# Two-layer multi-branch mixer network with modulated norms and gated feed-forward blocks

A Trainium2 kernel in Tile, and a series of changes to it. Each change is traced through the code, then its result is given.

The kernel carries four 128-token row tiles through feed-forward blocks and two mixer layers whose branches are attention, a state-space lane and a long convolution. Many matmul operands are split into a high and a low F32R part, and `mm3` sums three products per term in PSUM, where `psa` and `psy` hold four slots each. A start phase loads the first modulation weights, accumulates `pm` on the tensor engine and turns the normalised rows. Generators such as `mod_steps` and `hyena_filters` are advanced a step at a time inside other loops, so that their work fills gaps. The tensor engine keeps code order under `manual_schedule`; on the other engines data dependences, slot waits and the `after` edges set the order.

## The inputs

The reference program's inputs, by name, type and shape:

~~~text
x: float32 [1, 256, 1024]
c: float32 [1, 1024]
ctx: float32 [1, 256, 1024]
c_ctx: float32 [1024]
w_mod: float32 [2, 1024, 9216]
b_mod: float32 [2, 9216]
norm_g: float32 [2, 6, 1024]
ffn_w_in: float32 [2, 2, 1024, 5632]
ffn_w_out: float32 [2, 2, 2816, 1024]
w_in: float32 [2, 1024, 8256]
mla_g_q: float32 [2, 256]
mla_g_kv: float32 [2, 256]
mla_w_uq: float32 [2, 256, 4, 192]
mla_w_ukv: float32 [2, 256, 4, 256]
na_rpb: float32 [2, 8, 15, 31]
hy_conv_w: float32 [2, 3, 1536]
hy_conv_b: float32 [2, 1536]
hy_bias: float32 [2, 512]
hy_w1: float32 [2, 33, 64]
hy_b1: float32 [2, 64]
hy_freq1: float32 [2, 64]
hy_w2: float32 [2, 64, 64]
hy_b2: float32 [2, 64]
hy_freq2: float32 [2, 64]
hy_w3: float32 [2, 64, 1024]
s5_lam_re: float32 [2, 2, 32, 64]
s5_lam_im: float32 [2, 2, 32, 64]
s5_log_dt: float32 [2, 2, 32]
s5_b_re: float32 [2, 2, 32, 64, 16]
s5_b_im: float32 [2, 2, 32, 64, 16]
s5_c_re: float32 [2, 2, 32, 16, 64]
s5_c_im: float32 [2, 2, 32, 16, 64]
s5_d: float32 [2, 512]
s5_w_glu: float32 [2, 512, 1024]
s5_b_glu: float32 [2, 1024]
w_branch: float32 [2, 4, 512, 1024]
w_out: float32 [2, 1024, 1024]
~~~

## The kernel

This version passes the check below. Parts that the changes do not touch are left out, as marked.

~~~python
import math
from contextlib import ExitStack
import numpy as np
import concourse.bass as bass
import concourse.tile as tile
from concourse import mybir
from concourse.masks import make_identity
F32 = mybir.dt.float32
F32R = mybir.dt.float32r
BF16 = mybir.dt.bfloat16
AF = mybir.ActivationFunctionType
ALU = mybir.AluOpType
AX = mybir.AxisListType
P = 128
D = 1024
KT = 8
L = 2
NF = 22
NTOK = 512
EPS = 1e-6
EBASE = float(np.float32(np.e))
RMS_D = 32.0
Z_CKV, Z_KR, Z_NK, Z_U, Z_CQ, Z_NQ, Z_HY, Z_GATE = 0, 2, 3, 7, 11, 13, 17, 29
def _rope_swap():
    i = np.arange(64).reshape(2, 2, 16)
    return i[:, ::-1, :].reshape(64)
# ... lines 27 to 64 left out
NFIN = 6
RAW0 = 8
def layout(i):
# ... lines 68 to 91 left out
    cuts = np.cumsum([0, 256, 64, 512, 512, 512, 256, 512, 1536, 4096])
    part = lambda a: w[:, :, cuts[a] : cuts[a + 1]]
    kr = part(1)
    fm = np.concatenate(
# ... lines 96 to 115 left out
    def sp(a):
        return a.reshape(L, 2, 2, 8, 2, 64).transpose(4, 5, 0, 3, 1, 2).reshape(P, 64)
    dt = np.broadcast_to(i["s5_log_dt"][..., None], (L, 2, 32, 64))
    o["s5p"] = np.stack([sp(i["s5_lam_re"]), sp(i["s5_lam_im"]), sp(dt)], 1)
    def bp(a):
        return a.reshape(L, 2, 2, 8, 2, 64, 16).transpose(0, 3, 4, 5, 1, 2, 6)
    def cp(a):
        return a.reshape(L, 2, 2, 8, 2, 16, 64).transpose(0, 3, 4, 6, 1, 2, 5)
# ... lines 124 to 134 left out
def build(tc, A):
    nc = tc.nc
    V, S, G, T = nc.vector, nc.scalar, nc.gpsimd, nc.tensor
    st = ExitStack()
    PS = bass.MemoryType.PSUM
    def pool(stack, name, bufs=1, space=None, side=None):
        if space is None:
            return stack.enter_context(tc.tile_pool(name=name, bufs=bufs, side=side, reuse_waits="tile"))
        return stack.enter_context(tc.tile_pool(name=name, bufs=bufs, space=space))
    def dma(o, i):
        return nc.sync.dma_start(o, i)
    def after(*ins):
        stack = ExitStack()
        for i in ins:
            stack.enter_context(tc.issue_after(i.ins))
        return stack
    with st, tc.manual_schedule(engines={mybir.EngineType.PE}):
        cp = pool(st, "cp")
        hp = pool(st, "hp")
        wp = pool(st, "wp", 3)
        rp = pool(st, "rp", 4)
        sp = pool(st, "sp", 2)
        psa = pool(st, "psa", 4, PS)
        psy = pool(st, "psy", 4, PS)
        dp = pool(st, "dp", 1, bass.MemoryType.DRAM)
        ident = cp.tile([P, P], F32, name="ident")
        make_identity(nc, ident)
        mhalf = cp.tile([P, 4], F32, name="mhalf")
        V.memset(mhalf, -0.5)
        ones = cp.tile([P, 1], F32, name="ones")
        V.memset(ones, 1.0)
        xd = [dp.tile([P, D], F32, name=f"xd{t}") for t in range(4)]
        actd = [dp.tile([1, D], F32, name=f"actd{s}") for s in range(2)]
        def cmul(E, o_r, o_i, ar, ai, br, bi, tmp):
            E.tensor_tensor(o_r, ar, br, op=ALU.mult)
            E.tensor_tensor(tmp, ai, bi, op=ALU.mult)
            E.tensor_tensor(o_r, o_r, tmp, op=ALU.subtract)
            E.tensor_tensor(o_i, ar, bi, op=ALU.mult)
            E.tensor_tensor(tmp, ai, br, op=ALU.mult)
            E.tensor_tensor(o_i, o_i, tmp, op=ALU.add)
        def wchunk(src, shape, place=None):
            w = rp.tile(shape, F32, tag="raw", name="raw")
            dma(w, src)
            wh = place() if place else wp.tile(shape, F32R, tag="wh", name="wh")
            wl = place() if place else wp.tile(shape, F32R, tag="wl", name="wl")
            S.activation(wh, w, AF.Copy)
            V.tensor_tensor(wl, w, wh.bitcast(F32), op=ALU.subtract)
            return wh, wl
        def mm3(out, terms):
            n = len(terms)
            for i, (lh, ll, rh, rl) in enumerate(terms):
                T.matmul(out, lhsT=lh, rhs=rh, start=i == 0, stop=False)
                T.matmul(out, lhsT=lh, rhs=rl, start=False, stop=False)
                T.matmul(out, lhsT=ll, rhs=rh, start=False, stop=i == n - 1)
        def split(hi, lo, src, scale=1.0):
            S.activation(hi, src, AF.Copy, scale=scale)
            if scale == 1.0:
                V.tensor_tensor(lo, src, hi.bitcast(F32), op=ALU.subtract)
            else:
                V.scalar_tensor_tensor(lo, src, scale, hi.bitcast(F32), op0=ALU.mult, op1=ALU.subtract)
        mark = {}
        def rstd(ss0, ss1, n, w=1):
            v = sp.tile([P, 4], F32, tag="v", name="v", bufs=4)
            r = sp.tile([P, 4], F32, tag="r", name="r", bufs=4)
            if ss1 is None:
                V.tensor_scalar(v[:, :w], ss0, n * EPS, None, op0=ALU.add)
            else:
                V.scalar_tensor_tensor(v[:, :w], ss0, n * EPS, ss1, op0=ALU.add, op1=ALU.add)
            mark["pool"] = G.tensor_tensor(r[:, :w], v[:, :w], mhalf[:, :w], op=ALU.pow)
            return r
        md = [cp.tile([P, 2, 72], F32, name=f"md{l}") for l in range(L)]
        ngt = [cp.tile([P, 6, KT], F32, name=f"ng{l}") for l in range(L)]
        bmt = [cp.tile([P, 72], F32, name=f"bm{l}") for l in range(L)]
# ... lines 208 to 210 left out
        def mod_steps(l, js, act, raw=None):
            if callable(act):
                act = act()
            for j in js:
                ss = [1] if l == 1 and j >= 5 else [0, 1]
                for k in range(KT):
                    w = raw() if raw else rp.tile([P, D], F32, tag="raw", name="raw")
                    dma(w, A["wmod"][l, j, k])
                    c = j * KT + k
                    if 0 in ss or k % 2 == 0:
                        jk = sp.tile([P, D], BF16, tag="sq", name="jk", bufs=1)
                        V.scalar_tensor_tensor(
                            jk, w, 0.5, act[1], op0=ALU.mult, op1=ALU.mult, accum_out=md[l][:, 1, c : c + 1]
                        )
                    if 0 in ss or k % 2:
                        s = ss[0]
                        G.tensor_tensor(w, w, act[s], op=ALU.mult)
                        S.activation(w, w, AF.Copy, scale=0.5, accum_out=md[l][:, s, c : c + 1])
                    if k == KT - 1:
                        for s in ss:
                            m = md[l][:, s, j * KT : (j + 1) * KT]
                            V.tensor_tensor(m, m, bmt[l][:, j * KT : (j + 1) * KT], op=ALU.add)
                    yield
        def pre_coeff(l, base, gi, streams):
            a = cp.tile([P, 2, KT], F32, tag="pa", name="pa", bufs=2)
            for s in streams:
                V.scalar_tensor_tensor(
                    a[:, s], md[l][:, s, (base + 1) * KT : (base + 2) * KT], 1.0, ngt[l][:, gi], op0=ALU.add, op1=ALU.mult
                )
                V.tensor_scalar(a[:, s], a[:, s], RMS_D, None, op0=ALU.mult)
            return lambda s, k: (a[:, s, k : k + 1], md[l][:, s, base * KT + k : base * KT + k + 1])
        def gate_rows(l, base, gi, fac, streams):
            gr = cp.tile([P, 2, D], F32, tag="grow", name="grow", bufs=1)
            gc = cp.tile([P, 2, KT], F32, tag="gc", name="gc", bufs=2)
            for s in streams:
                V.scalar_tensor_tensor(
                    gc[:, s], md[l][:, s, (base + 2) * KT : (base + 3) * KT], fac * RMS_D, ngt[l][:, gi], op0=ALU.mult, op1=ALU.mult
                )
                for hf in range(2):
                    ps = psy.tile([P, 512], F32, tag="py", name="psg")
                    for j in range(4):
                        T.matmul(
                            ps[:, j * P : (j + 1) * P],
                            lhsT=gc[:, s, hf * 4 + j : hf * 4 + j + 1].to_broadcast([P, P]),
                            rhs=ident,
                            start=True,
                            stop=True,
                        )
                    S.activation(gr[:, s, hf * 512 : (hf + 1) * 512], ps, AF.Copy)
            return gr
        def new_h():
            hh = hp.tile([P, KT, NTOK], F32R, tag="hh", name="hh")
            hl = hp.tile([P, KT, NTOK], F32R, tag="hl", name="hl")
            return hh, hl
        def sumsq(ss, j, src):
            jk = sp.tile([P, D], BF16, tag="sq", name="sq", bufs=1)
            S.activation(jk[:, :512], src, AF.Square, accum_out=ss[:, j : j + 1])
        def norm_rows(xr, ss):
            r = rstd(ss[:, 0:1], ss[:, 1:2], D)
            xn = [sp.tile([P, 512], F32, tag="xn", name="xn", bufs=4) for _ in range(2)]
            V.tensor_scalar(xn[0], xr[:, :512], r[:, :1], None, op0=ALU.mult)
            S.activation(xn[1], xr[:, 512:], AF.Copy, scale=r[:, :1])
            return xn
        def norm_turn(xn):
            pts = [psa.tile([P, 512], F32, tag="pa", name="pt"), psy.tile([P, 512], F32, tag="py", name="pt")]
            for hf in range(2):
                for j in range(4):
                    T.transpose(pts[hf][:, j * P : (j + 1) * P], xn[hf][:, j * P : (j + 1) * P], ident)
            return pts
        def norm_cols(pts, t, coeff, h):
# ... lines 281 to 283 left out
            for hf in range(2):
                h3 = sp.tile([P, 4, P], F32, tag="h3", name="h3")
# ... lines 286 to 295 left out
                else:
                    mark["act"] = S.activation(hh[:, ks, c], h3, AF.Copy)
                mark["dve"] = V.tensor_tensor(hl[:, ks, c], h3, hh[:, ks, c].bitcast(F32), op=ALU.subtract)
        def boundary(m, ys, xr, nxt):
            s, gr = m // 2, nxt["gr"]
            ss = sp.tile([P, 2], F32, tag="ss2", name="ss2", bufs=4)
            tt = []
            for d in range(2):
                sumsq(ss, d, ys[d])
                tt.append(sp.tile([P, 512], F32, tag="t", name="tt"))
                V.tensor_tensor(tt[d], ys[d], gr[:, s, d * 512 : (d + 1) * 512], op=ALU.mult)
            r = rstd(ss[:, 0:1], ss[:, 1:2], D)
            s2 = sp.tile([P, 2], F32, tag="ss2", name="ss3", bufs=4)
            for d in range(2):
                dd = slice(d * 512, (d + 1) * 512)
                V.scalar_tensor_tensor(xr[:, dd], tt[d], r[:, :1], xr[:, dd], op0=ALU.mult, op1=ALU.add)
                if nxt["out"] is None:
                    sumsq(s2, d, xr[:, dd])
            if nxt["out"] is not None:
                dma(nxt["out"][m - 2], xr)
                return None
            xn = norm_rows(xr, s2)
            if m in nxt["keep"]:
                dma(xd[m], xr)
            def turn():
                norm_cols(norm_turn(xn), m, nxt["coeff"], nxt["h"])
            return turn
        def outproj(lhs, nk, wa, wb, toks, nxt, xpool2, place, step=lambda: None):
            na = (nk - NFIN) // 2
            ys = {}
            def om(m, d, kt, rh, rl):
                lh, ll = lhs(kt, m)
                o = ys[m][d]
                T.matmul(o, lhsT=lh, rhs=rh, start=kt == 0, stop=False)
                T.matmul(o, lhsT=lh, rhs=rl, start=False, stop=False)
                T.matmul(o, lhsT=ll, rhs=rh, start=False, stop=kt == nk - 1)
            for m in toks:
                ys[m] = [None, None]
            for d in range(2):
                for m in toks:
                    pl, tg = (psy, "py") if d == 0 else (psa, "pa")
                    ys[m][d] = pl.tile([P, 512], F32, tag=tg, name="y")
                for c in range(na):
# ... lines 339 to 343 left out
            W = [wchunk(wb[c], [P, D], place) for c in range(NFIN)]
            turns = []
            for i, m in enumerate(toks):
                xr = (xpool2() if i < 2 else xp).tile([P, D], F32, tag="xr", name="xr", bufs=2)
                dma(xr, nxt["src"][m])
                for d in range(2):
                    dd = slice(d * 512, (d + 1) * 512)
                    for c in range(NFIN):
                        om(m, d, nk - NFIN + c, W[c][0][:, dd], W[c][1][:, dd])
                    if i >= 2 and d == 0:
                        turns[i - 2]()
                turns.append(boundary(m, ys[m], xr, nxt))
            if nxt["out"] is not None:
                return []
            if len(toks) == 2:
# ... lines 359 to 362 left out
        LAT, CTX = slice(256, 512), slice(0, 256)
        def front(units, late):
            units[0](LAT)
            late[0]()
            units[1](LAT)
            late[1]()
            units[2](LAT)
            for u in units:
                u(CTX)
        def ffn(l, i, h, late, toks, nxt, gp, step, rows, fill):
            hh, hl = h
            g = []
            cs_all = slice(min(toks) * P, NTOK)
            def unit(f, ab):
                box = []
                def run(cs):
                    if not box:
                        box.append(wchunk(A["fin"][l, i, f, ab], [P, KT, P]))
                        box.append(psa.tile([P, 512], F32, tag="pa", name="pin"))
                    (wh, wl), ps = box
                    c = cs or cs_all
                    mm3(ps[:, c], [(wh[:, k], wl[:, k], hh[:, k, c], hl[:, k, c]) for k in range(KT)])
                    return ps
                return run
            def gate(f, ps):
                t = sp.tile([P, 512], F32, tag="t", name="t")
                S.activation(t[:, cs_all], ps[0][:, cs_all], AF.Tanh, scale=0.5)
                V.scalar_tensor_tensor(t[:, cs_all], t[:, cs_all], 1.0, ps[0][:, cs_all], op0=ALU.add, op1=ALU.mult)
                V.scalar_tensor_tensor(t[:, cs_all], t[:, cs_all], 0.5, ps[1][:, cs_all], op0=ALU.mult, op1=ALU.mult)
                gg = gp(f // 8).tile([P, 2, 512], F32R, tag="gg", name="gg", bufs=min(8, NF - f // 8 * 8))
                split(gg[:, 0, cs_all], gg[:, 1, cs_all], t[:, cs_all])
                g.append((gg[:, 0], gg[:, 1]))
            for f in range(NF):
                u = [unit(f, ab) for ab in range(2)]
                if late and f == 0:
                    u2 = [unit(1, ab) for ab in range(2)]
                    pss = []
                    def keep(v):
                        def run(cs):
                            ps = v(cs)
                            if cs is CTX:
                                pss.append(ps)
                                if len(pss) == 2:
                                    gate(0, pss)
                        return run
                    front([keep(u[0]), keep(u[1]), keep(u2[0])], late)
                elif late and f == 1:
                    gate(1, [pss[2], u2[1](None)])
                else:
                    gate(f, [v(None) for v in u])
                step()
                if f == NF - 3:
                    nxt["gr"] = rows()
            def lhs(kt, m):
                ms = slice(m * P, (m + 1) * P)
                return g[kt][0][:, ms], g[kt][1][:, ms]
            n_ = [0]
            def place():
                n_[0] += 1
                return gp((n_[0] - 1) // 8).tile([P, 2, 512], F32R, tag="gg", name="wf", bufs=8).rearrange("p a b -> p (a b)")
            fill()
            return outproj(lhs, NF, A["foa"][l, i], A["fob"][l, i], toks, nxt, lambda: gp(3), place, step)
        xp = pool(st, "xp", 2)
        xsrc = [A["ctx"][0], A["ctx"][1], A["x"][0], A["x"][1]]
        TALL = [2, 3, 0, 1]
        TLAT = [2, 3]
        def act_load():
            a = [xp.tile([P, D], F32, tag="xr", name="act") for _ in range(2)]
            for s in range(2):
                dma(a[s], actd[s].to_broadcast([P, D]))
            return a
        s5d = [dp.tile([P, 32, S5_TAB], F32, name=f"s5d{l}") for l in range(L)]
        Hd = [dp.tile([P, 4, 512], F32, name=f"Hd{l}") for l in range(L)]
        def stepper(gens, n, skip=0):
            todo = [g for g in gens]
            state = {"left": n, "count": sum(c for _, c in todo), "skip": skip}
            def step():
                if state["skip"]:
                    state["skip"] -= 1
                    return
                k = -(-state["count"] // max(state["left"], 1))
                state["left"] -= 1
                for _ in range(k):
                    while todo:
                        try:
                            next(todo[0][0])
                            state["count"] -= 1
                            break
                        except StopIteration:
                            todo.pop(0)
            return step
        class Gates:
            def __init__(self, stack, name, before=None):
                self.stack, self.name, self.before, self.pools = stack, name, before or {}, []
            def __call__(self, i):
                while len(self.pools) <= i:
                    n = len(self.pools)
                    if n in self.before:
                        self.before[n]()
                    self.pools.append(pool(self.stack, f"gp{self.name}{n}"))
                return self.pools[i]
        with ExitStack() as fs:
            with ExitStack() as s0:
                tp = pool(s0, "start")
                act = [tp.tile([P, D], F32, name=f"act{s}") for s in range(2)]
                acf = tp.tile([P, 2, KT], F32, name="acf")
                dma(acf, A["ccf"])
                acg = tp.tile([P, 2, KT], F32, name="acg")
                S.activation(acg, acf, AF.Tanh, scale=0.5)
                V.scalar_tensor_tensor(acf, acg, 1.0, acf, op0=ALU.add, op1=ALU.mult)
                for s in range(2):
                    for hf in range(2):
                        ps = psa.tile([P, 512], F32, tag="pa", name="psr")
# ... lines 476 to 486 left out
                for t in TALL:
                    xs0[t] = tp.tile([P, D], F32, name=f"x0_{t}")
                raw0 = lambda: tp.tile([P, D], F32, tag="raw0", name="raw0", bufs=RAW0)
                ms0 = mod_steps(0, [0], act, raw0)
                pm = [psy.tile([P, 512], F32, tag="py", name="pm1") for _ in range(2)]
                def rows0(t, load=True):
                    if load:
                        dma(xs0[t], xsrc[t])
                    ss = sp.tile([P, 2], F32, tag="ss2", name="ss2", bufs=4)
                    for d in range(2):
                        sumsq(ss, d, xs0[t][:, d * 512 : (d + 1) * 512])
                    xn0[t] = norm_rows(xs0[t], ss)
                for k in range(KT):
                    next(ms0)
                    w = raw0()
                    mark["sp"] = dma(w, A["wm1"][k])
                    for d in range(2):
                        T.matmul(
                            pm[d][0:2], lhsT=acf[:, :, k], rhs=w[:, d * 512 : (d + 1) * 512], start=k == 0, stop=k == KT - 1
                        )
                    if k in (1, 3):
                        rows0(TALL[k // 2])
                    if k in (5, 6):
                        pt0[TALL[k - 5]] = norm_turn(xn0[TALL[k - 5]])
                row = tp.tile([2, D], F32, name="mrow")
                for d in range(2):
                    S.activation(row[:, d * 512 : (d + 1) * 512], pm[d][0:2], AF.Copy, scale=0.5)
                pmt = psy.tile([P, 512], F32, tag="py", name="pmt")
# ... lines 515 to 521 left out
                for t in TLAT:
                    norm_cols(pt0[t], t, co, h)
                late = []
                with after(mark["sp"]):
                    for t in TALL[2:]:
                        dma(xs0[t], xsrc[t])
                for t in TALL[2:]:
                    with after(mark["act"], mark["dve"]):
                        rows0(t, False)
                    late.append(lambda t=t: norm_cols(norm_turn(xn0[t]), t, co, h))
            nxt = {}
            gp = Gates(fs, "A")
            gp(0)
            with ExitStack() as s1:
                tp5 = pool(s1, "s5s")
                with tc.high_priority(offset=-300), after(mark["sp"], mark["pool"], mark["dve"]):
                    setup_s5(tc, A, s5d, tp5, dma, cmul)
            gp(1)
            hs = ExitStack()
            hyp = hs.enter_context(tc.tile_pool(name="hym", bufs=1, reuse_waits="tile"))
            def close_hy():
                for _ in hyg:
                    pass
                hs.close()
            gp.before[2] = close_hy
            hyg = hyena_filters(tc, A, hyp, psy, Hd, dma)
            def fill0():
                nxt.update(src=xsrc, out=None, keep=TALL, coeff=pre_coeff(0, 3, 2, [0, 1]), h=new_h())
            acts = []
            def acts0():
                if not acts:
                    with after(mark["sp"]):
                        acts.extend(act_load())
                return acts
            st0 = stepper([(mod_steps(0, [2, 3, 4], acts0), 24), (mod_steps(0, [5, 6, 7, 8], acts0), 32)], 33, 5)
            def step0():
                st0()
                with after(mark["sp"], mark["dve"]):
                    next(hyg, None)
            late = ffn(0, 0, h, late, TALL, nxt, gp, step0, lambda: gate_rows(0, 0, 1, 0.5, [0, 1]), fill0)
            h = nxt["h"]
        E = dict(locals())
        for l in range(L):
            last = l == L - 1
            toks = TLAT if last else TALL
            streams = [1] if last else [0, 1]
            nx = dict(src=xd, out=None, keep=toks)
            late = mixer(E, l, h, late, toks, streams, nx)
            h = nx["h"]
            with ExitStack() as fs:
                gp = Gates(fs, f"B{l}")
                if last:
                    n3 = dict(src=xd, out=A["out"], keep=[])
                    ffn(l, 1, h, late, toks, n3, gp, lambda: None, lambda: gate_rows(l, 6, 5, 0.5, streams), lambda: None)
                else:
                    n3 = dict(src=xd, out=None, keep=TALL)
                    def fill1():
                        n3.update(coeff=pre_coeff(1, 0, 0, [0, 1]), h=new_h())
                    st1 = stepper([(mod_steps(1, [0, 1, 2, 3, 4], act_load), 40)], 32, 2)
                    late = ffn(l, 1, h, late, toks, n3, gp, st1, lambda: gate_rows(l, 6, 5, 0.5, streams), fill1)
                    h = n3["h"]
            if not last:
                with ExitStack() as fs:
                    gp = Gates(fs, "C")
                    n4 = dict(src=xd, out=None, keep=TLAT)
                    def fill2():
                        n4.update(coeff=pre_coeff(1, 3, 2, [0, 1]), h=new_h())
                    st2 = stepper([(mod_steps(1, [5, 6, 7, 8], act_load), 32)], 32, 2)
                    late = ffn(1, 0, h, late, TALL, n4, gp, st2, lambda: gate_rows(1, 0, 1, 0.5, [0, 1]), fill2)
                    h = n4["h"]
def sincos(V, sp, name, shape, ang, out_s, out_cm1):
    n = sp.tile(shape, F32, tag=name + "n", name="scn", bufs=1)
    q = sp.tile(shape, F32, tag=name + "q", name="scq", bufs=1)
    z = sp.tile(shape, F32, tag=name + "z", name="scz", bufs=1)
# ... lines 596 to 622 left out
def hyena_filters(tc, A, hp, psy, Hd, dma):
    nc = tc.nc
    V, S, T = nc.vector, nc.scalar, nc.tensor
    zft = hp.tile([33, 256], F32, name="zft")
    dma(zft, A["zft"])
    dft = hp.tile([P, 2, 2, 256], F32, name="dft0")
    dma(dft, A["dftf"])
    dec = hp.tile([P, 2, 512], F32, name="dec0")
    dma(dec, A["decay"])
    for l in range(L):
        hv = hp.tile([64, 4], F32, tag="hv", name="hv")
        dma(hv, A["hv"][l])
        w1 = hp.tile([33, 64], F32, tag="w1", name="w1")
        dma(w1, A["hw1"][l])
        w2 = hp.tile([64, 64], F32, tag="w2", name="w2")
        dma(w2, A["hw2"][l])
        w3 = hp.tile([64, D], F32, tag="w3", name="w3")
        dma(w3, A["hw3"][l])
        hyd = hp.tile([1, 512], F32, tag="hyd", name="hyd")
# ... lines 642 to 645 left out
        for i, w in enumerate((w1, w2)):
            ps = psy.tile([P, 512], F32, tag="py", name="psm")
            T.matmul(ps[:64, :256], lhsT=w, rhs=cur, start=True, stop=True)
            a = hp.tile([64, 256], F32, tag="a", name="a")
            n = hp.tile([64, 256], F32, tag="n", name="n")
# ... lines 651 to 655 left out
            cur = hp.tile([64, 256], F32, tag="cur", name="cur")
            S.activation(cur, a, AF.Sin)
            yield
            yield
        fsd = []
        for nt in range(2):
            f12 = []
            for j in range(2):
                ps = psy.tile([P, 512], F32, tag="py", name="psm")
                T.matmul(ps, lhsT=cur[:, nt * P : (nt + 1) * P], rhs=w3[:, j * 512 : (j + 1) * 512], start=True, stop=True)
                f = hp.tile([P, 512], F32, tag="f12", name="f12", bufs=2)
                V.tensor_tensor(f, ps, dec[:, nt], op=ALU.mult)
                f12.append(f)
            su = hp.tile([P, 512], F32, tag="su", name="su", bufs=4)
# ... lines 670 to 672 left out
            df = hp.tile([P, 512], F32, tag="su", name="df", bufs=4)
# ... lines 674 to 676 left out
        for ri in range(2):
            for kt in range(2):
                ps = psy.tile([P, 512], F32, tag="py", name="psm")
# ... lines 680 to 683 left out
                H = hp.tile([P, 512], F32, tag="f12", name="H", bufs=2)
                S.activation(H, ps, AF.Copy)
                dma(Hd[l][:, ri * 2 + kt], H)
            yield
S5_TAB = 69
def s5_views(t):
    v = {"wr": t[:, :, 0:8], "wi": t[:, :, 8:16], "vr": t[:, :, 16:25], "vi": t[:, :, 25:34]}
    for i, k in enumerate(("p1r", "p1i", "p8r", "p8i")):
        v[k] = t[:, :, 34 + 8 * i : 42 + 8 * i]
    v.update(kr=t[:, :, 66], ki=t[:, :, 67], r8=t[:, :, 68])
    return v
def setup_s5(tc, A, s5d, tp, dma, cmul):
    nc = tc.nc
    V, S, G = nc.vector, nc.scalar, nc.gpsimd
    C = L * 32
    tab = tp.tile([P, C, S5_TAB], F32, name="s5tab")
    t5 = s5_views(tab)
    kr, ki, r8 = (t5[k] for k in ("kr", "ki", "r8"))
    pw = [tp.tile([P, C, 9], F32, name=f"s5pw{i}") for i in range(2)]
    tl = lambda n: tp.tile([P, C], F32, name="s5s_" + n)
    prm = tp.tile([P, 3, C], F32, name="s5s_prm")
# ... lines 705 to 740 left out
    def powers(tr, ti, zr, zi, n):
# ... lines 742 to 745 left out
        tmp = tp.tile([P, C, 4], F32, tag="s5pt", name="s5pt")
        cr, ci = zr, zi
        for w in (2, 4, 8):
            nr = tp.tile([P, C], F32, tag="s5nr", name="s5nr", bufs=2)
            ni = tp.tile([P, C], F32, tag="s5ni", name="s5ni", bufs=2)
            cmul(V, nr, ni, cr, ci, cr, ci, tmp[:, :, 0])
            cr, ci = nr, ni
            if w < 8:
                bc = lambda x: x.unsqueeze(2).to_broadcast([P, C, w])
                cmul(V, tr[:, :, w : 2 * w], ti[:, :, w : 2 * w], tr[:, :, :w], ti[:, :, :w], bc(cr), bc(ci), tmp[:, :, :w])
            elif n > 8:
# ... lines 757 to 769 left out
    def phases(key):
        for i, c in enumerate("ri"):
            f = pw[i].rearrange("p (a d e) k -> p d a e k", d=2, e=2)
            w = t5[key + c].rearrange("p (a d e) k -> p d a e k", d=2, e=2)
            for e in range(2):
                V.tensor_copy(w[:, 0, :, e], f[:, 0, :, e, 0:8])
                V.tensor_copy(w[:, 1, :, e], f[:, 1, :, e, 7::-1])
# ... lines 777 to 779 left out
    for _ in range(3):
        nr = tp.tile([P, C], F32, tag="s5nr", name="s5nr", bufs=2)
        ni = tp.tile([P, C], F32, tag="s5ni", name="s5ni", bufs=2)
# ... lines 783 to 797 left out
    def __init__(self, gen):
        self.gen, self.at, self.cond, self.done = gen, 0.0, None, False
class Loom:
    def __init__(self):
        self.now = 0.0
    def run(self, lanes, fill=()):
# ... lines 804 to 806 left out
        while not all(x.done for x in lanes):
            live = [x for x in every if not x.done and (x.cond is None or x.cond())]
            ready = [x for x in live if x.at <= self.now]
            x = ready[0] if ready else min(live, key=lambda y: y.at)
            self.now = max(self.now, x.at)
            try:
                r = next(x.gen)
            except StopIteration:
                x.done = True
# ... lines 816 to 818 left out
def mixer(E, l, h, late, toks, streams, nx):
    tc, A = E["tc"], E["A"]
    nc = tc.nc
    V, S, G, T = nc.vector, nc.scalar, nc.gpsimd, nc.tensor
    pool, dma = E["pool"], E["dma"]
    cp, sp, dp, psa, psy = E["cp"], E["sp"], E["dp"], E["psa"], E["psy"]
    wchunk, mm3, split, rstd, cmul = E["wchunk"], E["mm3"], E["split"], E["rstd"], E["cmul"]
    ident, ones, mhalf = E["ident"], E["ones"], E["mhalf"]
    hh, hl = h
    lo = min(toks) * P
    NA = slice(lo, NTOK)
    FULL = slice(0, NTOK)
    nf = 1.0 if lo == 0 else 0.5
    UNIT = 5120.0
    loom = Loom()
    def pa():
        return psa.tile([P, 512], F32, tag="pa", name="pm")
    def py():
        return psy.tile([P, 512], F32, tag="py", name="pn")
    def zunit(ti, full=False):
        box = []
        def run(cs=None):
            if not box:
                box.append(wchunk(A["winf"][l, ti], [P, KT, P]))
                box.append(pa())
            W, ps = box
            c = cs or (FULL if full else NA)
# ... lines 846 to 848 left out
    def zfm(ti, full=False):
        return zunit(ti, full)()
    def fine(o, terms, cs):
        n = len(terms)
        for i, (lh, ll, rh, rl) in enumerate(terms):
            T.matmul(o, lhsT=lh, rhs=rh, start=i == 0, stop=False)
            T.matmul(o, lhsT=lh, rhs=rl, start=False, stop=False)
            T.matmul(o, lhsT=ll, rhs=rh, start=False, stop=i == n - 1)
            if i % 2 == 1 and i < n - 1:
                yield UNIT / 4 * (1.0 if cs.stop - cs.start == NTOK else 0.5), 0
    def zfine(ti, cs):
        W = wchunk(A["winf"][l, ti], [P, KT, P])
        ps = pa()
        yield from fine(ps[:, cs], [(W[0][:, k], W[1][:, k], hh[:, k, cs], hl[:, k, cs]) for k in range(KT)], cs)
        return ps
    ms = ExitStack()
    with ms:
        mp = pool(ms, f"mp{l}")
        acc = [None] * KT
        done = set()
        def brt():
            return (
                mp.tile([P, NTOK], F32R, tag="brh", name="brh", bufs=8),
                mp.tile([P, NTOK], F32R, tag="brl", name="brl", bufs=8),
            )
        early = []
        def gates_early(n):
            for j in range(KT):
                ps = yield from zfine(Z_GATE + n * 8 + j, NA)
                tg = acc[j][:, 0:lo]
                S.activation(tg, ps[:, NA], AF.Tanh, scale=0.5)
                early.append(tg)
                yield UNIT / 4 * nf, 0
        def merge(n, br):
            for jp in range(4):
                tgs = []
                for jj in range(2):
# ... lines 886 to 889 left out
                    tg = mp.tile([P, NTOK], F32, tag="tg", name="tg", bufs=2)
# ... lines 891 to 894 left out
                for jj in range(2):
                    j, tg = jp * 2 + jj, tgs[jj]
                    pp = pa()
                    js = slice(jj * P, (jj + 1) * P)
                    yield from fine(
                        pp[:, NA], [(wb[0][:, k, js], wb[1][:, k, js], br[k][0][:, NA], br[k][1][:, NA]) for k in range(4)], NA
                    )
                    if acc[j] is None:
                        acc[j] = mp.tile([P, NTOK], F32, tag="acc", name="acc", bufs=KT)
# ... lines 904 to 912 left out
        ud = dp.tile([P, 32, 64], F32, name=f"ud{l}")
        def fill_lane():
            udv = ud.rearrange("(s h) g c -> g h s c", h=16)
            for q in range(4):
                ps = yield from zfine(Z_U + q, FULL)
                u = sp.tile([P, 8, 64], F32, tag="t", name="u")
# ... lines 919 to 925 left out
            for n, k in ((0, "a"), (3, "d"), (1, "b")):
                yield 0, 0, lambda: k in br
                yield from merge(n, br[k])
                done.add(k)
# ... lines 930 to 933 left out
        def softmax(ps, nk, pool_, tag):
            nm = sp.tile([P, 1], F32, tag="nm", name="nm", bufs=4)
            V.tensor_reduce(nm, ps[:, :nk], AX.X, ALU.max, negate=True)
            pr = pool_.tile([P, NTOK], F32, tag=tag, name="pr", bufs=2)
            sm = sp.tile([P, 1], F32, tag="sm", name="sm", bufs=4)
            S.activation(pr[:, :nk], ps[:, :nk], AF.Exp, bias=nm, accum_out=sm)
            rs = sp.tile([P, 1], F32, tag="rs", name="rs", bufs=4)
# ... lines 941 to 943 left out
        def turned(pr, nk, pool_):
            pt = py()
            for k in range(nk // P):
                T.transpose(pt[:, k * P : (k + 1) * P], pr[:, k * P : (k + 1) * P], ident)
            ptS = pool_.tile([P, NTOK], F32, tag="pts", name="pts", bufs=2)
            S.activation(ptS[:, :nk], pt[:, :nk], AF.Copy)
            return ptS
        with ExitStack() as as_:
            ap = pool(as_, f"ap{l}")
            rope = ap.tile([P, 256], F32, name="rope")
            dma(rope, A["rope"])
            gq = ap.tile([P, 2], F32, name="gq")
            dma(gq, A["gq"][l])
            V.tensor_scalar(gq, gq, 16.0, None, op0=ALU.mult)
            gkv = ap.tile([P, 2], F32, name="gkv")
            dma(gkv, A["gkv"][l])
            V.tensor_scalar(gkv, gkv, 16.0, None, op0=ALU.mult)
            mask = ap.tile([P, 256], F32, name="mask")
            dma(mask, A["mask"])
            mscale = float(192.0**-0.5)
            def rope_evac(out, ps, b, cs, scale):
# ... lines 965 to 967 left out
                tmp = sp.tile([P, 512], F32, tag="t", name="rt")[:, :256]
# ... lines 969 to 971 left out
            def squares(pss, cs):
                ck, sqs = [], []
                for ps in pss:
                    c = ap.tile([P, NTOK], F32, tag="ck", name="ck", bufs=2)
                    S.activation(c[:, cs], ps[:, cs], AF.Copy)
                    q = sp.tile([P, NTOK], F32, tag="h3", name="t")
# ... lines 978 to 981 left out
            def sums(sqs, t0):
                pss = py()
                for t in range(t0, 4):
                    for i in range(2):
                        T.matmul(pss[:, t : t + 1], lhsT=sqs[i][:, t * P : (t + 1) * P], rhs=ones, start=i == 0, stop=i == 1)
                sv = sp.tile([P, 4], F32, tag="sv", name="sv")
                S.activation(sv[:, t0:4], pss[:, t0:4], AF.Copy)
                return rstd(sv[:, t0:4], None, 256, 4 - t0)
            def normed(ck, r, t0, gvec):
                cs = slice(t0 * P, NTOK)
                prb = py()
                for t in range(t0, 4):
                    T.matmul(
# ... lines 995 to 1007 left out
            krT = ap.tile([P, NTOK], F32, name="krT")
            first = []
            def keep(v):
# ... lines 1011 to 1018 left out
                return run
            E["front"]([keep(zunit(Z_CKV)), keep(zunit(Z_CKV + 1)), keep(zunit(Z_KR))], late)
            S.activation(krT[64:128], krT[0:64], AF.Copy)
            def mla():
# ... lines 1023 to 1035 left out
                for hp_ in range(2):
# ... lines 1037 to 1039 left out
                    for hq in range(2):
                        ps = pa()
                        mm3(ps, [(wkv[0][:, k, hq, 0:128], wkv[1][:, k, hq, 0:128], ckvn[k][0], ckvn[k][1]) for k in range(2)])
                        kn.append(ap.tile([P, NTOK], F32, tag="kn", name="kn", bufs=2))
                        S.activation(kn[hq], ps, AF.Copy)
                        yield UNIT / 4, 0
                    qr = ap.tile([P, NTOK], F32, tag="qr", name="qr", bufs=1)
                    for hq in range(2):
                        for part in range(2):
# ... lines 1049 to 1054 left out
                            if part == 0:
                                qn.append(ap.tile([P, NTOK], F32, tag="qn", name="qn", bufs=2))
# ... lines 1057 to 1060 left out
                    vt = ap.tile([P, 4, 256], F32, tag="vt", name="vt", bufs=1)
# ... lines 1062 to 1110 left out
            nvt = [ap.tile([P, NTOK], F32, tag="nv", name="nv", bufs=4) for _ in range(4)]
            nqk = {}
            nstart = [0]
            def na_proj():
                for hf in range(2):
                    pv = [pa(), pa()]
                    W = [wchunk(A["winv"][l, hf, c], [P, 4, 256]) for c in range(2)]
# ... lines 1118 to 1132 left out
                for hp_ in range(4):
                    yield 0, 0, lambda: nstart[0] >= hp_ - 1
                    ps = yield from zfine(Z_NK + hp_, FULL)
                    nk_ = ap.tile([P, NTOK], F32, tag="nk", name="nk", bufs=2)
# ... lines 1137 to 1139 left out
                    nq_ = ap.tile([P, NTOK], F32, tag="nq", name="nq", bufs=2)
# ... lines 1141 to 1143 left out
            def na_jobs():
                out = []
                yield 0, 0, lambda: "a" in br
                for hp_ in range(4):
                    bt = ap.tile([P, 2, 2, 256], F32, tag="bt", name="bt", bufs=1)
# ... lines 1149 to 1194 left out
        with ExitStack() as hs:
            yp = pool(hs, f"yp{l}")
            dftf = yp.tile([P, 2, 2, 256], F32, name="dftf")
            dma(dftf, A["dftf"])
            dfti = yp.tile([P, 2, 2, 256], F32, name="dfti")
            dma(dfti, A["dfti"])
            cw = yp.tile([P, 12, 3], F32, name="cw")
            dma(cw, A["cw"][l])
            cb = yp.tile([P, 12], F32, name="cb")
            dma(cb, A["cb"][l])
            Ht = yp.tile([P, 4, 512], F32, name="Ht")
# ... lines 1206 to 1219 left out
            sT = yp.tile([P, 4, 512], F32, name="sT")
            x0 = []
            def hy_in():
                t0 = lo // P
                def turn(i, v):
                    ps = py()
                    for t in sorted(toks):
                        T.transpose(ps[:, t * P : (t + 1) * P], v[:, t * P : (t + 1) * P], ident)
                    S.activation(
                        sT[:, t0:4, i * P : (i + 1) * P], ps[:, NA].rearrange("p (t c) -> p t c", c=P), AF.Copy
                    )
                prev = None
                for i in range(4):
                    v = sp.tile([P, NTOK], F32, tag="t", name="t")
                    conv(i, v)
                    yield UNIT * nf, 0
                    x1 = sp.tile([P, NTOK], F32, tag="h3", name="pr")
# ... lines 1237 to 1242 left out
                c = yp.tile([P, NTOK], F32, tag="x0", name="x0", bufs=4)
# ... lines 1244 to 1248 left out
            def hy_x0():
                for i in range(1, 4):
                    c = yp.tile([P, NTOK], F32, tag="x0", name="x0", bufs=4)
                    conv(8 + i, c)
                    x0.append(c)
                    yield UNIT * nf, 0
            def hy_out():
                yield 0, 700
                out = [None] * 4
                for s in streams:
                    Y = {}
                    for kt in range(2):
# ... lines 1261 to 1268 left out
                        yr = yp.tile([P, 512], F32, tag="Y", name="Y", bufs=4)
                        yi = yp.tile([P, 512], F32, tag="Y", name="Y", bufs=4)
                        tm = sp.tile([P, NTOK], F32, tag="t", name="t")
# ... lines 1272 to 1274 left out
                        tm = sp.tile([P, NTOK], F32, tag="t", name="t")
# ... lines 1276 to 1314 left out
        mh, ml = (mo.tile([P, KT, NTOK], F32R, name=n) for n in ("mh", "ml"))
# ... lines 1316 to 1319 left out
        def lhs(kt, m):
            s_ = slice(m * P, (m + 1) * P)
            return mh[:, kt, s_], ml[:, kt, s_]
        ms.close()
        with os_ as xs:
            xq = []
            def place():
                return xpool2().tile([P, D], F32R, tag="wf", name="wf", bufs=2 * NFIN)
            def xpool2():
                if not xq:
                    xq.append(pool(xs, f"mx{l}"))
                return xq[0]
            return E["outproj"](lhs, KT, A["woa"][l], A["wob"][l], toks, nx, xpool2, place)
def s5_lane(E, l, lo, ud, pa, py, brt, vp, br, done):
# ... lines 1334 to 1336 left out
    V, S, G, T = nc.vector, nc.scalar, nc.gpsimd, nc.tensor
    NA = slice(lo, NTOK)
# ... lines 1339 to 1341 left out
    d5 = vp.tile([P, L, 8], F32, name="d5")
    dma(d5, A["s5d"])
    eye = vp.tile([P, 16], F32, name="eye16")
    dma(eye, A["eye16"])
    bgh = vp.tile([P, 8], F32, name="bgh")
# ... lines 1347 to 1351 left out
    X = {}
    def prep(sl):
        s5t = vp.tile([P, 4, S5_TAB], F32, tag="s5t", name="s5t", bufs=2)
        dma(s5t, E["s5d"][l][:, sl * 4 : sl * 4 + 4])
        s5 = s5_views(s5t)
        prm = vp.tile([P, 4, 4, 16], F32, tag="prm", name="prm", bufs=2)
        dma(prm, A["s5bc"][l, sl].rearrange("p a (x h) -> p a x h", h=16))
        ut = vp.tile([P, 2, 2, 64], F32, tag="ut", name="ut", bufs=2)
        dma(ut, udr[:, :, sl * 2 : sl * 2 + 2])
        tmp = vp.tile([P, 4, 9, 16], F32, tag="tmp", name="tmp", bufs=1)
        bbt = vp.tile([P, 144], F32, tag="bb", name="bb", bufs=2)
# ... lines 1363 to 1366 left out
        wt = vp.tile([P, 2, 4, 8, 16], F32, tag="wt", name="wt", bufs=1)
        vv = vp.tile([P, 2, 4, 9, 16], F32, tag="vv", name="vv", bufs=2)
# ... lines 1369 to 1376 left out
        rot = vp.tile([P, 2, 4, 8, 8], F32, tag="rot", name="rot", bufs=2)
# ... lines 1378 to 1381 left out
        dec = vp.tile([P, 2, 2, 2, 64], F32, tag="dec", name="dec5", bufs=1)
# ... lines 1383 to 1388 left out
    def prep2(sl):
        x_ = X[sl]
        s5, wt, bb = x_["s5"], x_["wt"], x_["bbv"]
        tv = sp.tile([P, 512], F32, tag="t", name="t")
        cmul(
            V, wt[:, 0], wt[:, 1], bk(s5["wr"], 8), bk(s5["wi"], 8), bh(bb[:, 0], 8), bh(bb[:, 1], 8),
            tv.rearrange("p (x s h) -> p x s h", s=8, h=16),
        )
    def inner(sl):
# ... lines 1398 to 1413 left out
        strip = vp.tile([P, 240], F32, tag="strip", name="strip", bufs=1)
# ... lines 1415 to 1420 left out
        sd = dp.tile([4, 32, 240], F32, tag="sd", name="sd", bufs=2)
        dma(sd.rearrange("q h d -> (q h) d"), strip)
        tz = vp.tile([P, 4, P], F32, tag="tz", name="tz", bufs=2)
# ... lines 1424 to 1426 left out
    def weights(sl):
        W = vp.tile([P, 2, 4, P], F32, tag="W", name="W", bufs=1)
        for ri in range(2):
            ps = py()
            for x in range(4):
                T.transpose(ps[:, x * P : (x + 1) * P], X[sl]["wt"][:, ri, x], ident)
            S.activation(W[:, ri], ps, AF.Copy)
        X[sl]["W"] = W
    def states(sl):
# ... lines 1436 to 1452 left out
        xq = vp.tile([P, 512], F32, tag="xq", name="xq", bufs=1)
        tv = sp.tile([P, 512], F32, tag="t", name="t")
# ... lines 1455 to 1458 left out
        sc = vp.tile([P, 528], F32, tag="sc", name="sc", bufs=1)[:, :512]
# ... lines 1460 to 1462 left out
        spv = vp.tile([P, 528], F32, tag="sc", name="spv", bufs=1).rearrange("p (d r e c) -> p d r e c", d=2, r=2, e=2)
# ... lines 1464 to 1518 left out
    for sl in range(8):
        if sl % 4 == 0:
            yc = vp.tile([P, 8, P], F32, tag="yc", name="yc", bufs=1)
# ... lines 1522 to 1536 left out
        if sl % 4 == 3:
# ... lines 1538 to 1542 left out
            for b in range(8 // nt):
# ... lines 1544 to 1546 left out
                a = sp.tile([P, NTOK], F32, tag="h3", name="pr")
# ... lines 1548 to 1559 left out
    for j in range(4):
        W = wchunk(A["wglu"][l, j], [P, 4, 2, P])
# ... lines 1562 to 1573 left out
        t = sp.tile([P, NTOK], F32, tag="t", name="t")
        S.activation(t[:, NA], pg[1][:, NA], AF.Tanh, scale=0.5, bias=bgh[:, 4 + j : 5 + j])
        u = sp.tile([P, NTOK], F32, tag="h3", name="pr")
# ... lines 1577 to 1583 left out
UNIT_GLU = 5120.0
def kernel(**inputs):
# ... lines 1586 to 1589 left out
    A = {}
    for name, a in arrays.items():
        A[name] = nc.dram_tensor(name, a.shape, mybir.dt.from_np(a.dtype), kind="ExternalInput").ap()
    A["out"] = nc.dram_tensor("out", (2, P, D), F32, kind="ExternalOutput").ap()
# ... lines 1594 to 1598 left out
~~~

## The check

Each version is built for the chip and then run in the instruction-level simulator with its race detector on. The run must end, and the outputs must be finite and agree with the reference within bounds. A version can fail by a data race (a PSUM bank conflict among them), a semaphore race, a deadlock, NaN or inf, wrong values, a read of memory that it has not written, or a refusal by the build. The simulator fills memory that was never written with NaN and refuses most reads of bytes that still belong to an earlier tile. Tile gives a tile its slot at its first write; tiles of one tag take their slots in the order in which the code first writes them, while other ready work may be reordered; a deadlock over slots is found when the kernel is built.

## Change 1, to the kernel above

~~~diff
--- before.py
+++ after.py
@@ -63,7 +63,8 @@
     c["eye16"] = e.reshape(P, 16)
     return c
 NFIN = 6
-RAW0 = 8
+RAW0 = 7
+HYS = (1, 2, 2, 2, 2, 3, 3, 2)
 def layout(i):
     i = {k: np.asarray(v) for k, v in i.items()}
     o = {}
@@ -496,8 +497,12 @@
                     for d in range(2):
                         sumsq(ss, d, xs0[t][:, d * 512 : (d + 1) * 512])
                     xn0[t] = norm_rows(xs0[t], ss)
+                hyp = pool(s0, "hym")
+                hyg = hyena_filters(tc, A, hyp, psa, Hd, dma)
                 for k in range(KT):
                     next(ms0)
+                    for _ in range(HYS[k]):
+                        next(hyg, None)
                     w = raw0()
                     mark["sp"] = dma(w, A["wm1"][k])
                     for d in range(2):
@@ -508,6 +513,8 @@
                         rows0(TALL[k // 2])
                     if k in (5, 6):
                         pt0[TALL[k - 5]] = norm_turn(xn0[TALL[k - 5]])
+                for _ in hyg:
+                    pass
                 row = tp.tile([2, D], F32, name="mrow")
                 for d in range(2):
                     S.activation(row[:, d * 512 : (d + 1) * 512], pm[d][0:2], AF.Copy, scale=0.5)
@@ -532,19 +539,11 @@
             nxt = {}
             gp = Gates(fs, "A")
             gp(0)
+            gp(1)
             with ExitStack() as s1:
                 tp5 = pool(s1, "s5s")
                 with tc.high_priority(offset=-300), after(mark["sp"], mark["pool"], mark["dve"]):
                     setup_s5(tc, A, s5d, tp5, dma, cmul)
-            gp(1)
-            hs = ExitStack()
-            hyp = hs.enter_context(tc.tile_pool(name="hym", bufs=1, reuse_waits="tile"))
-            def close_hy():
-                for _ in hyg:
-                    pass
-                hs.close()
-            gp.before[2] = close_hy
-            hyg = hyena_filters(tc, A, hyp, psy, Hd, dma)
             def fill0():
                 nxt.update(src=xsrc, out=None, keep=TALL, coeff=pre_coeff(0, 3, 2, [0, 1]), h=new_h())
             acts = []
@@ -553,12 +552,8 @@
                     with after(mark["sp"]):
                         acts.extend(act_load())
                 return acts
-            st0 = stepper([(mod_steps(0, [2, 3, 4], acts0), 24), (mod_steps(0, [5, 6, 7, 8], acts0), 32)], 33, 5)
-            def step0():
-                st0()
-                with after(mark["sp"], mark["dve"]):
-                    next(hyg, None)
-            late = ffn(0, 0, h, late, TALL, nxt, gp, step0, lambda: gate_rows(0, 0, 1, 0.5, [0, 1]), fill0)
+            st0 = stepper([(mod_steps(0, [2, 3, 4], acts0), 24), (mod_steps(0, [5, 6, 7, 8], acts0), 32)], 33, 3)
+            late = ffn(0, 0, h, late, TALL, nxt, gp, st0, lambda: gate_rows(0, 0, 1, 0.5, [0, 1]), fill0)
             h = nxt["h"]
         E = dict(locals())
         for l in range(L):
@@ -620,7 +615,7 @@
     V.scalar_tensor_tensor(r, n, -c1, ang, op0=ALU.mult, op1=ALU.add)
     V.scalar_tensor_tensor(r, n, -c2, r, op0=ALU.mult, op1=ALU.add)
     V.scalar_tensor_tensor(r, n, -c3, r, op0=ALU.mult, op1=ALU.add)
-def hyena_filters(tc, A, hp, psy, Hd, dma):
+def hyena_filters(tc, A, hp, psa, Hd, dma):
     nc = tc.nc
     V, S, T = nc.vector, nc.scalar, nc.tensor
     zft = hp.tile([33, 256], F32, name="zft")
@@ -644,7 +639,7 @@
             yield
         cur = zft
         for i, w in enumerate((w1, w2)):
-            ps = psy.tile([P, 512], F32, tag="py", name="psm")
+            ps = psa.tile([P, 512], F32, tag="pa", name="psm")
             T.matmul(ps[:64, :256], lhsT=w, rhs=cur, start=True, stop=True)
             a = hp.tile([64, 256], F32, tag="a", name="a")
             n = hp.tile([64, 256], F32, tag="n", name="n")
@@ -661,7 +656,7 @@
         for nt in range(2):
             f12 = []
             for j in range(2):
-                ps = psy.tile([P, 512], F32, tag="py", name="psm")
+                ps = psa.tile([P, 512], F32, tag="pa", name="psm")
                 T.matmul(ps, lhsT=cur[:, nt * P : (nt + 1) * P], rhs=w3[:, j * 512 : (j + 1) * 512], start=True, stop=True)
                 f = hp.tile([P, 512], F32, tag="f12", name="f12", bufs=2)
                 V.tensor_tensor(f, ps, dec[:, nt], op=ALU.mult)
@@ -676,7 +671,7 @@
             yield
         for ri in range(2):
             for kt in range(2):
-                ps = psy.tile([P, 512], F32, tag="py", name="psm")
+                ps = psa.tile([P, 512], F32, tag="pa", name="psm")
                 for nt in range(2):
                     T.matmul(
                         ps, lhsT=dft[:, ri, nt, kt * P : (kt + 1) * P], rhs=fsd[nt][ri], start=nt == 0, stop=nt == 1
@@ -684,7 +679,7 @@
                 H = hp.tile([P, 512], F32, tag="f12", name="H", bufs=2)
                 S.activation(H, ps, AF.Copy)
                 dma(Hd[l][:, ri * 2 + kt], H)
-            yield
+                yield
 S5_TAB = 69
 def s5_views(t):
     v = {"wr": t[:, :, 0:8], "wi": t[:, :, 8:16], "vr": t[:, :, 16:25], "vi": t[:, :, 25:34]}
~~~

The change runs `hyena_filters` inside the start phase, paced by `HYS` with `psm` moved to tag `pa`, cuts `RAW0` to 7, opens `gp(1)` earlier and drops `step0`. Two things are to be checked: whether every `psm` tile can get a `pa` slot while `norm_turn`'s `pt` tiles are held, and whether `hyg` has written all of `Hd` before `hym` closes.

`psa` has four slots of tag `pa`. `norm_turn` takes one at `k = 5` and one at `k = 6`, and `norm_cols(pt0[t], t, co, h)` consumes those `pt` tiles only after the loop, which leaves two slots for `psm`. Each `psm` is consumed within its own generator step, for example by `V.tensor_tensor(f, ps, dec[:, nt], op=ALU.mult)` or `S.activation(H, ps, AF.Copy)`. These readers wait for no later PE instruction, so although PE keeps code order a `pa` slot always comes back. `pm` sits apart in two `py` slots. Each `raw0` tile is read in the `k` step that loads it, so seven slots still rotate, and `gp(1)` is now open together with `s5s`, so the two share no bytes.

Behind `cur = zft` each pass yields 4 times for the layers, 2 for `nt` and 4 for `ri`/`kt`, at least 20 in all. `HYS` sums to 17, and `for _ in hyg:` runs the rest before `row`, inside `s0`, which owns `hym`. All eight `dma(Hd[l][:, ri * 2 + kt], H)` are therefore issued ahead of every `mixer` call.

With skip 3, `st0` works in 17 calls up to `f = 19`, two items each: 34, where `gate_rows` needs the first 8.

Verdict: it passes the check.

Result: the version passed the check.

## Change 2, on top of change 1

~~~diff
--- before.py
+++ after.py
@@ -498,7 +498,7 @@
                         sumsq(ss, d, xs0[t][:, d * 512 : (d + 1) * 512])
                     xn0[t] = norm_rows(xs0[t], ss)
                 hyp = pool(s0, "hym")
-                hyg = hyena_filters(tc, A, hyp, psa, Hd, dma)
+                hyg = hyena_filters(tc, A, hyp, psy, Hd, dma)
                 for k in range(KT):
                     next(ms0)
                     for _ in range(HYS[k]):
@@ -615,7 +615,7 @@
     V.scalar_tensor_tensor(r, n, -c1, ang, op0=ALU.mult, op1=ALU.add)
     V.scalar_tensor_tensor(r, n, -c2, r, op0=ALU.mult, op1=ALU.add)
     V.scalar_tensor_tensor(r, n, -c3, r, op0=ALU.mult, op1=ALU.add)
-def hyena_filters(tc, A, hp, psa, Hd, dma):
+def hyena_filters(tc, A, hp, psy, Hd, dma):
     nc = tc.nc
     V, S, T = nc.vector, nc.scalar, nc.tensor
     zft = hp.tile([33, 256], F32, name="zft")
@@ -639,7 +639,7 @@
             yield
         cur = zft
         for i, w in enumerate((w1, w2)):
-            ps = psa.tile([P, 512], F32, tag="pa", name="psm")
+            ps = psy.tile([P, 512], F32, tag="py", name="psm")
             T.matmul(ps[:64, :256], lhsT=w, rhs=cur, start=True, stop=True)
             a = hp.tile([64, 256], F32, tag="a", name="a")
             n = hp.tile([64, 256], F32, tag="n", name="n")
@@ -651,12 +651,11 @@
             cur = hp.tile([64, 256], F32, tag="cur", name="cur")
             S.activation(cur, a, AF.Sin)
             yield
-            yield
         fsd = []
         for nt in range(2):
             f12 = []
             for j in range(2):
-                ps = psa.tile([P, 512], F32, tag="pa", name="psm")
+                ps = psy.tile([P, 512], F32, tag="py", name="psm")
                 T.matmul(ps, lhsT=cur[:, nt * P : (nt + 1) * P], rhs=w3[:, j * 512 : (j + 1) * 512], start=True, stop=True)
                 f = hp.tile([P, 512], F32, tag="f12", name="f12", bufs=2)
                 V.tensor_tensor(f, ps, dec[:, nt], op=ALU.mult)
@@ -671,7 +670,7 @@
             yield
         for ri in range(2):
             for kt in range(2):
-                ps = psa.tile([P, 512], F32, tag="pa", name="psm")
+                ps = psy.tile([P, 512], F32, tag="py", name="psm")
                 for nt in range(2):
                     T.matmul(
                         ps, lhsT=dft[:, ri, nt, kt * P : (kt + 1) * P], rhs=fsd[nt][ri], start=nt == 0, stop=nt == 1
~~~

The change moves the `psm` tiles of `hyena_filters` from `psa` to `psy` and removes one `yield` after each Sin activation. Two things are to be checked: whether `HYS` and the draining loop still run `hyg` to its end while `hym` is open, and whether every `psm` tile can get a `py` slot while `pm` and the `pt` tiles of `norm_turn` are held.

The two passes hold 16 yields behind `cur = zft` (2 for the layers, 2 for `nt`, 4 for `ri`/`kt` in each), and the one above it adds at most two. `HYS` takes 17, `for _ in hyg:` takes what remains, and `hym` closes later with `s0`. That place holds.

`psy` has four `py` slots. The two `pm` tiles take theirs at `k = 0` and keep them until `row` is copied out. `norm_turn` takes a third at `k = 5` and the fourth at `k = 6`. By then 15 steps are spent, so the next step, at `k = 7`, lies in the second pass's `ri`/`kt` loop, and its `psm` finds no free slot.

PE keeps code order, so this matmul stands in front of the `k = 7` matmuls that finish `pm`. Without them `row` cannot be read out and `pm` stays held. The `pt` tiles wait for `norm_cols`, whose coefficients need modulation block 1; `mod_steps(0, [0], act, raw0)` gives only block 0, and block 1 comes from `A["wm1"]` through `pm`. All four holders wait on the blocked matmul: a deadlock.

Verdict: it deadlocks.

Result: the version deadlocked.

~~~text
DeadlockException: Deadlock detected!
Tile wh_1044 (needed by I-1046, InstActivation from kernel.py::181) is waiting for a slot of tag 'wh' (without tag= or offset=, a tile's tag is its name) of pool 'wp' (bufs=3); all of that tag's slots are held by wh_824, wh_879, wh_934.
Tile raw_1180 (needed by I-1181, InstDMACopy from kernel.py::146) is waiting for a slot of tag 'raw' (without tag= or offset=, a tile's tag is its name) of pool 'rp' (bufs=4); all of that tag's slots are held by raw_1042, raw_1080, raw_1111, raw_1149.
Tile xr_3513 (needed by I-3514, InstDMACopy from kernel.py::146) is waiting for a slot of tag 'xr' (without tag= or offset=, a tile's tag is its name) of pool 'xp' (bufs=2); all of that tag's slots are held by act_1218, act_1219.
[cut]
~~~

## Change 3, to the kernel above

~~~diff
--- before.py
+++ after.py
@@ -553,12 +553,8 @@
                     with after(mark["sp"]):
                         acts.extend(act_load())
                 return acts
-            st0 = stepper([(mod_steps(0, [2, 3, 4], acts0), 24), (mod_steps(0, [5, 6, 7, 8], acts0), 32)], 33, 5)
-            def step0():
-                st0()
-                with after(mark["sp"], mark["dve"]):
-                    next(hyg, None)
-            late = ffn(0, 0, h, late, TALL, nxt, gp, step0, lambda: gate_rows(0, 0, 1, 0.5, [0, 1]), fill0)
+            st0 = stepper([(mod_steps(0, [2, 3, 4], acts0), 24), (mod_steps(0, [5, 6, 7, 8], acts0), 32)], 33, 3)
+            late = ffn(0, 0, h, late, TALL, nxt, gp, st0, lambda: gate_rows(0, 0, 1, 0.5, [0, 1]), fill0)
             h = nxt["h"]
         E = dict(locals())
         for l in range(L):
~~~

The change removes `step0`, so that `ffn` calls `st0` directly and no longer advances `hyg`, and lowers the skip from 5 to 3. Two things are to be checked: whether `close_hy` runs all of `hyg`, with slots for its tiles, before `hym` closes and `mixer` reads `Hd`, and whether `st0` issues the `md[0]` columns before `gate_rows` and `fill0` read them.

`hyg` is a generator whose body has not started when `ffn` begins. At `f = 16`, `gate` calls `gp(f // 8)`; only pools 0 and 1 exist, so `self.before[2]()` calls `close_hy`. Its loop `for _ in hyg:` runs both passes to the end, with all eight `dma(Hd[l][:, ri * 2 + kt], H)`, and only then comes `hs.close()`. Every `mixer` call stands later in the code.

The `psm` tiles take `py`, which has four slots. The `pin` tiles use `pa`; the `late` turns at `f = 0` hand their `py` tiles to `norm_cols` in the same call; `psg` and `y` come later. No holder's readers stand behind the `psm` matmuls, so each slot returns through that step's own vector or scalar read.

`st0` now skips `f = 0` to `f = 2`. It spreads 56 items over 33 calls, two per call at first. Up to `f = 19` that is 17 calls and 34 items; `gate_rows` reads block 2, the first 8. `fill0` follows `f = 21`, after 38 items, and reads blocks 3 and 4, done at item 24.

Verdict: it passes the check.

Result: the version passed the check.

## Change 4, on top of change 1

~~~diff
--- before.py
+++ after.py
@@ -552,8 +552,12 @@
                     with after(mark["sp"]):
                         acts.extend(act_load())
                 return acts
-            st0 = stepper([(mod_steps(0, [2, 3, 4], acts0), 24), (mod_steps(0, [5, 6, 7, 8], acts0), 32)], 33, 3)
-            late = ffn(0, 0, h, late, TALL, nxt, gp, st0, lambda: gate_rows(0, 0, 1, 0.5, [0, 1]), fill0)
+            st0 = stepper([(mod_steps(0, [2, 3, 4], acts0), 24), (mod_steps(0, [5, 6, 7, 8], acts0), 32)], 33, 5)
+            def step0():
+                st0()
+                with after(mark["sp"], mark["dve"]):
+                    next(hyg, None)
+            late = ffn(0, 0, h, late, TALL, nxt, gp, step0, lambda: gate_rows(0, 0, 1, 0.5, [0, 1]), fill0)
             h = nxt["h"]
         E = dict(locals())
         for l in range(L):
@@ -650,7 +654,6 @@
             V.tensor_scalar(a, a, 3.1415925, -3.1415925, op0=ALU.min, op1=ALU.max)
             cur = hp.tile([64, 256], F32, tag="cur", name="cur")
             S.activation(cur, a, AF.Sin)
-            yield
             yield
         fsd = []
         for nt in range(2):
~~~

The change restores `step0`, which calls `st0` with a skip of 5 and then `next(hyg, None)`, and removes one `yield` after each Sin activation. Two things are to be checked: whether `step0` issues no instruction on a tile of `hym` after that pool closes, and whether each `psm` tile can get a `pa` slot with the new pacing under `HYS`.

`for _ in hyg:` still stands after the `k` loop and before `row`, so the generator is exhausted inside `s0`, where `hym` is open, with all eight `Hd` copies issued. When `step0` later calls `next(hyg, None)`, a finished generator returns `None` and traces nothing, so the `after` block around it is empty and no `hym` tile is touched. `mark["sp"]` and `mark["dve"]` were set in the start phase. With skip 5, `st0` works in 15 calls up to `f = 19`, two items each: 30, against the 8 that `gate_rows` needs. `fill0` comes after 34, and needs 24.

`psa` has four `pa` slots. Fewer yields bring more `psm` tiles into earlier `k` steps, but the long-lived holders stay two: the `pt` tiles of `norm_turn` at `k = 5` and `k = 6`. Two slots remain. Each `psm` is emptied by its own step, as `V.tensor_tensor(f, ps, dec[:, nt], op=ALU.mult)` and `S.activation(H, ps, AF.Copy)` show, without needing a later PE instruction. The in-order PE therefore always gets its next slot.

Verdict: it passes the check.

Result: the version passed the check.

## Change 5, on top of change 4

~~~diff
--- before.py
+++ after.py
@@ -498,7 +498,7 @@
                         sumsq(ss, d, xs0[t][:, d * 512 : (d + 1) * 512])
                     xn0[t] = norm_rows(xs0[t], ss)
                 hyp = pool(s0, "hym")
-                hyg = hyena_filters(tc, A, hyp, psa, Hd, dma)
+                hyg = hyena_filters(tc, A, hyp, psy, Hd, dma)
                 for k in range(KT):
                     next(ms0)
                     for _ in range(HYS[k]):
@@ -539,7 +539,6 @@
             nxt = {}
             gp = Gates(fs, "A")
             gp(0)
-            gp(1)
             with ExitStack() as s1:
                 tp5 = pool(s1, "s5s")
                 with tc.high_priority(offset=-300), after(mark["sp"], mark["pool"], mark["dve"]):
@@ -619,7 +618,7 @@
     V.scalar_tensor_tensor(r, n, -c1, ang, op0=ALU.mult, op1=ALU.add)
     V.scalar_tensor_tensor(r, n, -c2, r, op0=ALU.mult, op1=ALU.add)
     V.scalar_tensor_tensor(r, n, -c3, r, op0=ALU.mult, op1=ALU.add)
-def hyena_filters(tc, A, hp, psa, Hd, dma):
+def hyena_filters(tc, A, hp, psy, Hd, dma):
     nc = tc.nc
     V, S, T = nc.vector, nc.scalar, nc.tensor
     zft = hp.tile([33, 256], F32, name="zft")
@@ -643,7 +642,7 @@
             yield
         cur = zft
         for i, w in enumerate((w1, w2)):
-            ps = psa.tile([P, 512], F32, tag="pa", name="psm")
+            ps = psy.tile([P, 512], F32, tag="py", name="psm")
             T.matmul(ps[:64, :256], lhsT=w, rhs=cur, start=True, stop=True)
             a = hp.tile([64, 256], F32, tag="a", name="a")
             n = hp.tile([64, 256], F32, tag="n", name="n")
@@ -659,7 +658,7 @@
         for nt in range(2):
             f12 = []
             for j in range(2):
-                ps = psa.tile([P, 512], F32, tag="pa", name="psm")
+                ps = psy.tile([P, 512], F32, tag="py", name="psm")
                 T.matmul(ps, lhsT=cur[:, nt * P : (nt + 1) * P], rhs=w3[:, j * 512 : (j + 1) * 512], start=True, stop=True)
                 f = hp.tile([P, 512], F32, tag="f12", name="f12", bufs=2)
                 V.tensor_tensor(f, ps, dec[:, nt], op=ALU.mult)
@@ -674,7 +673,7 @@
             yield
         for ri in range(2):
             for kt in range(2):
-                ps = psa.tile([P, 512], F32, tag="pa", name="psm")
+                ps = psy.tile([P, 512], F32, tag="py", name="psm")
                 for nt in range(2):
                     T.matmul(
                         ps, lhsT=dft[:, ri, nt, kt * P : (kt + 1) * P], rhs=fsd[nt][ri], start=nt == 0, stop=nt == 1
~~~

The change moves the `psm` tiles of `hyena_filters` from `psa` to `psy` and removes the early `gp(1)`, leaving that pool to its first use in `ffn`. Two things are to be checked: whether `psm` can always get a `py` slot beside `pm` and the `pt` tiles of `norm_turn`, and whether the later pool's `gg` tiles wait for `s5s` tiles whose bytes they reuse.

`pm` takes two of the four `py` slots at `k = 0` and keeps them until `S.activation(row[:, d * 512 : (d + 1) * 512], pm[d][0:2], AF.Copy, scale=0.5)`. `norm_turn` takes one more at `k = 5` and the last at `k = 6`. `HYS` has then spent 15 steps. The two passes hold 16 yields behind `cur = zft` and at most two above it, so the first step at `k = 7` is in the second pass's `ri`/`kt` loop and asks for a fifth slot for `psm`.

Under `manual_schedule` PE stops at that `psm` matmul, in front of the `k = 7` matmuls into `pm`. `pm` stays unfinished, so `row` cannot release its two slots. `norm_cols` must consume the two `pt` tiles, but its coefficients need modulation block 1, which only `A["wm1"]`, through `pm`, supplies. Every holder waits for the matmul that waits for them.

`gp(1)` would open at `f = 8`, after `s5s` closed, with `reuse_waits="tile"` ordering its bytes; `setup_s5` uses no tensor engine. PE never reaches those units, so the `py` circle is met first.

Verdict: it deadlocks.

Result: the version deadlocked.

~~~text
DeadlockException: Deadlock detected!
Tile wh_1041 (needed by I-1043, InstActivation from kernel.py::181) is waiting for a slot of tag 'wh' (without tag= or offset=, a tile's tag is its name) of pool 'wp' (bufs=3); all of that tag's slots are held by wh_821, wh_876, wh_931.
Tile raw_1177 (needed by I-1178, InstDMACopy from kernel.py::146) is waiting for a slot of tag 'raw' (without tag= or offset=, a tile's tag is its name) of pool 'rp' (bufs=4); all of that tag's slots are held by raw_1039, raw_1077, raw_1108, raw_1146.
Tile xr_3513 (needed by I-3514, InstDMACopy from kernel.py::146) is waiting for a slot of tag 'xr' (without tag= or offset=, a tile's tag is its name) of pool 'xp' (bufs=2); all of that tag's slots are held by act_1353, act_1354.
[cut]
~~~
